# A change to a kernel

A Trainium2 kernel in raw Bass. Each change is traced through the code before it is run; then its result is given, and at the end why.

## The inputs

From the reference program:

~~~python
D_MODEL = 1024
BATCH = 1
SEQ = 512
DEPTH = 2
HEAD_DIM = 64
NSA_HEADS = 16
NSA_GROUPS = 2
NSA_HPG = NSA_HEADS // NSA_GROUPS
NSA_WIDTH = NSA_HEADS * HEAD_DIM
CMP_BLOCK = 32
CMP_STRIDE = 16
CMP_HIDDEN = 2 * HEAD_DIM
SEL_BLOCK = 64
SEL_TOPK = 8
WINDOW = 512
SEL_Q_BLOCK = 64
FOX_HEADS = 16
FOX_WIDTH = FOX_HEADS * HEAD_DIM
Q_BLOCK = 128
ROPE_THETA = 10000.0
RMS_EPS = 1e-6
NEG_INF = -1e30
FORCED_SCORE = 1e4
SPLITS = (
    NSA_WIDTH,
    3 * 2 * NSA_GROUPS * HEAD_DIM,
    3 * NSA_HEADS,
    NSA_WIDTH,
    FOX_WIDTH,
    FOX_WIDTH,
    FOX_WIDTH,
    FOX_HEADS,
    FOX_WIDTH,
    2 * D_MODEL,
)
IN_COLS = sum(SPLITS)
kernel_name = 'nsa_fox_gated_hybrid'
_drawn_inputs = setup_inputs
def setup_inputs(seed: int = 0) -> dict:
    key = jax.random.key(seed)
    ks = jax.random.split(key, 14)
    f32 = jnp.float32
    def nrm(k, shape, scale):
        return jax.random.normal(k, shape, f32) * scale
    return {
        'x': nrm(ks[0], (BATCH, SEQ, D_MODEL), 1.0),
        'norm_g': 1.0 + nrm(ks[1], (DEPTH, D_MODEL), 0.01),
        'w_in': nrm(ks[2], (DEPTH, D_MODEL, IN_COLS), D_MODEL ** -0.5),
        'b_forget': jax.random.uniform(ks[3], (DEPTH, FOX_HEADS), f32, 1.0, 5.0),
        'cmp_pe_k': nrm(ks[4], (DEPTH, CMP_BLOCK, HEAD_DIM), 0.1),
        'cmp_w1_k': nrm(ks[5], (DEPTH, CMP_BLOCK * HEAD_DIM, CMP_HIDDEN), (CMP_BLOCK * HEAD_DIM) ** -0.5),
        'cmp_w2_k': nrm(ks[6], (DEPTH, CMP_HIDDEN, HEAD_DIM), CMP_HIDDEN ** -0.5),
        'cmp_pe_v': nrm(ks[7], (DEPTH, CMP_BLOCK, HEAD_DIM), 0.1),
        'cmp_w1_v': nrm(ks[8], (DEPTH, CMP_BLOCK * HEAD_DIM, CMP_HIDDEN), (CMP_BLOCK * HEAD_DIM) ** -0.5),
        'cmp_w2_v': nrm(ks[9], (DEPTH, CMP_HIDDEN, HEAD_DIM), CMP_HIDDEN ** -0.5),
        'w_proj_nsa': nrm(ks[10], (DEPTH, NSA_WIDTH, D_MODEL), NSA_WIDTH ** -0.5),
        'w_proj_fox': nrm(ks[11], (DEPTH, FOX_WIDTH, D_MODEL), FOX_WIDTH ** -0.5),
        'w_out': nrm(ks[12], (DEPTH, D_MODEL, D_MODEL), D_MODEL ** -0.5),
        'final_g': 1.0 + nrm(ks[13], (D_MODEL,), 0.01),
    }
def setup_inputs(seed=0):
    import zlib
    import numpy as np
    out = dict(_drawn_inputs(seed))
    spreads = {}
    factors = {'norm_g': 8.0,
     'cmp_pe_k': 8.0,
     'cmp_w1_k': 2.826,
     'cmp_w2_k': 2.778,
     'cmp_pe_v': 4.951,
     'final_g': 5.485}
    for name, (base, spread) in spreads.items():
        noise = np.random.default_rng([zlib.crc32(name.encode()), seed]).standard_normal(out[name].shape)
        drawn = base * np.exp(spread * noise) if base else spread * noise
        out[name] = __import__('jax').numpy.asarray(drawn.astype(out[name].dtype))
    for name, factor in factors.items():
        out[name] = (out[name] * factor).astype(out[name].dtype)
    return out
~~~

## The kernel

This version passes the check below. Parts that the changes do not touch are left out, as marked.

~~~python
from contextlib import ExitStack
import numpy as np
import concourse.bass as bass
from concourse import mybir
F32 = mybir.dt.float32
F32R = mybir.dt.float32r
ALU = mybir.AluOpType
ACT = mybir.ActivationFunctionType
AX_X = mybir.AxisListType.X
P = 128
T = 512
D = 1024
DEPTH = 2
HD = 64
HEADS = 16
PAIRS = HEADS // 2
GROUPS = 2
KT = D // P
QT = T // P
CMP_BLOCK, CMP_STRIDE = 32, 16
N_CMP = (T - CMP_BLOCK) // CMP_STRIDE + 1
N_PAD = 32
GF = 4 * HEADS
CJ = CMP_BLOCK // 2
# ... lines 25 to 30 left out
C_G = C_KV + 3 * 2 * GROUPS * HD
C_ZA = C_G + 3 * HEADS
# ... lines 33 to 36 left out
C_ZB = C_F + HEADS
# ... lines 38 to 40 left out
KV_UNITS = [(C_KV, P), (C_KV + P, P), (C_G, 3 * HEADS), (C_F, HEADS),
# ... lines 42 to 48 left out
C_PLACE = 2 * CJ * P + 2 * HD + GROUPS * T + 2 * CJ * GROUPS * N_PAD + 4 * GROUPS * N_PAD
GAINS, PLACES = (DEPTH + 1) * KT, 2 * DEPTH * CJ
# ... lines 51 to 53 left out
    level = 0.0
    while sum(max(0.0, level - b) for b in busy) < total:
        level += 0.05
    cum, done = [], 0.0
    for b in busy:
        done += max(0.0, level - b)
        cum.append(min(total, int(done)))
    cum[-1] = total
    return cum
class Plan:
    def __init__(self, last=False):
        self.last = last
        self.slots = CYCLE_STEPS + (LAG_PV if last else 0)
        busy = [0.0] * self.slots
        for s in range(self.slots):
            for lag, costs in ((-1, (1.0, 1.0, 1.5, 2.0)), (LAG_TURN, (0.5, 1.0, 1.5, 2.0)),
                               (LAG_PV, (0.0, 0.0, 0.0, 5.6))):
                if not last or 0 <= s - lag < CYCLE_STEPS or s - lag < 0:
                    busy[s] += costs[(s - lag) % QT]
        for s, cost in ((1, 2.0), (5, 2.0), (9, 1.0), (17, 1.0)):
            busy[s] += cost
        self.cum = spread(24 * 6, busy)
        self.begin, self.end = {}, []
        for u in range(6):
            first = next(s for s in range(self.slots) if self.cum[s] > 24 * u)
            self.begin.setdefault(first, []).append(u)
            self.end.append(next(s for s in range(self.slots) if self.cum[s] >= 24 * u + 24))
class Cycle:
    def __init__(self, l, i, g, first=False, last=False, next_g=None):
        self.l, self.i, self.g, self.first, self.last = l, i, g, first, last
        self.next_g = g if next_g is None else next_g
        self.plan = Plan(last)
        self.half = l * (U_ALL // 2) + U_CYCLE // 2 + 3 * i
        self.nsa, self.fox = Pair(True, l, i, g), Pair(False, l, i, g)
    def unit(self, u):
        return self.half + u // 2, u % 2
    def step(self, s):
        if s < 0:
            return None if self.first else (Pair(False, self.l, self.i - 1, self.g), 8 + s)
        if s < 16:
            return self.nsa, s
        if s < CYCLE_STEPS:
            return self.fox, s - 16
        return None if self.last else (Pair(True, self.l, self.i + 1, self.next_g), s - CYCLE_STEPS)
class Pair:
    def __init__(self, nsa, l, i, group):
        self.nsa, self.l, self.i, self.g = nsa, l, i, group
        self.steps = 16 if nsa else 8
        self.b = 0 if nsa else 1
        self.s0 = l * S_ALL + CYCLE_STEPS * i + (0 if nsa else 16)
        self.a0 = l * A_ALL + 6 * i + (0 if nsa else 4)
        self.r = l * (2 * PAIRS) + 2 * i + (0 if nsa else 1)
        self.m = l * PAIRS + i
    def atts(self):
        if self.nsa:
            return [(h, s, 1 + s) for h in range(2) for s in range(2)]
        return [(h, h, None) for h in range(2)]
def bass_trunk(nc, x, norm_g, w_in, b_forget, pe_k, w1_k, w2_k, pe_v, w1_v, w2_v, w_nsa, w_fox,
               w_out, final_g, rope_c, rope_s, out):
    ctx = ExitStack()
    with ctx:
        scope = [ctx]
        def sb(name, shape, dt=F32):
            return scope[-1].enter_context(nc.sbuf_tensor(name, shape, dt))
        def psum(name, shape):
            return ctx.enter_context(nc.psum_tensor(name, shape, F32))
        def sem(name):
            return ctx.enter_context(nc.semaphore(name))
        u_hi = sb("u_hi", [P, KT, T], F32R)
        u_lo = sb("u_lo", [P, KT, T], F32R)
        rstd = sb("rstd", [P, T])
        w_raw = sb("w_raw", [P, 2, KT, P])
        w_hi = sb("w_hi", [P, 2, KT, P], F32R)
        w_lo = sb("w_lo", [P, 2, KT, P], F32R)
        cosT = sb("cosT", [P, T])
        sinT = sb("sinT", [P, T])
        causal = sb("causal", [P, T])
        cmp_mask = sb("cmp_mask", [P, QT, 2, N_PAD])
        ident = sb("ident", [P, P])
        ones = sb("ones", [P, P])
# ... lines 134 to 147 stand in the diff
        with ExitStack() as own_place:
            scope.append(own_place)
            y_all = [sb(f"y_all{n}", [P, PAIRS, T]) for n in range(2)]
            scope.pop()
        with ExitStack() as own_place:
            scope.append(own_place)
            m_hi = sb("m_hi", [P, KT, T], F32R)
            m_lo = sb("m_lo", [P, KT, T], F32R)
            scope.pop()
        with ExitStack() as own_place:
            scope.append(own_place)
            c_raw = sb("c_raw", [P, 2, T])
            g_th = sb("g_th", [3 * HEADS, T])
            gf_w = sb("gf_w", [P, KT, P], F32R)
            gf_low = sb("gf_low", [GF, T])
            gf = sb("gf", [GF, T])
            f_a = sb("f_a", [GF, T])
            f_b = sb("f_b", [GF, T])
            f_hi = sb("f_hi", [GF, T], F32R)
            f_lo = sb("f_lo", [GF, T], F32R)
            q_turn = sb("q_turn", [P, T])
            scope.pop()
        sb("place_of_y_and_m", [P, 2, KT, T])
        with ExitStack() as own_place:
            scope.append(own_place)
            xT = sb("xT", [P, KT, T])
            scope.pop()
        with ExitStack() as own:
            scope.append(own)
            v_pair = sb("v_pair", [P, 2, 2, QT, 2 * HD], F32R)
            o_low = sb("o_low", [HD, 2, T])
            v_fox = sb("v_fox", [P, 2, QT, 2 * HD], F32R)
            pt_hi = sb("pt_hi", [P, 2, PT_COLS], F32R)
            pt_lo = sb("pt_lo", [P, 2, PT_COLS], F32R)
            prob = sb("prob", [P, SM_RING, T])
            kf_hi = sb("kf_hi", [P, 2, T], F32R)
            kf_lo = sb("kf_lo", [P, 2, T], F32R)
            kk_hi = sb("kk_hi", [P, 2, 2, T], F32R)
            kk_lo = sb("kk_lo", [P, 2, 2, T], F32R)
            q_raw = sb("q_raw", [P, T])
            q_swap = sb("q_swap", [P, T])
            q_rope = sb("q_rope", [P, T])
            z_silu = sb("z_silu", [P, 2, T])
            z_th = sb("z_th", [P, T])
            qk_raw = sb("qk_raw", [P, T])
            pc = sb("pc", [P, 2 * QT, N_PAD])
            pc_t = sb("pc_t", [P, T], F32R)
            pc_max = sb("pc_max", [P, 2 * QT])
            pc_sum = sb("pc_sum", [P, 2 * QT])
            pc_inv = sb("pc_inv", [P, 2 * QT])
            scope.pop()
        with ExitStack() as own:
            scope.append(own)
            sb("xT_under_norm", [P, KT, T])
            squares = sb("squares", [P, 2, T])
            sq_sum = sb("sq_sum", [P, T])
            rstd_diag = sb("rstd_diag", [P, QT, P])
            c_w1 = sb("c_w1", [P, 2, CJ, P])
            c_w2 = sb("c_w2", [P, 2, HD])
            c_src = sb("c_src", [P, 2, GROUPS, T // 2])
            c_blk = sb("c_blk", [P, 2, CJ, GROUPS, N_PAD])
            c_th = sb("c_th", [P, 2, GROUPS * N_PAD])
            c_hid = sb("c_hid", [P, 2, GROUPS * N_PAD])
            scope.pop()
        with ExitStack() as own:
            scope.append(own)
            sb("xT_under_merge", [P, KT, T])
            yt_hi = [sb("yt_hi0", [P, KT, T], F32R), sb("yt_hi1", [P, KT, T], F32R)]
            yt_lo = [sb("yt_lo0", [P, KT, T], F32R)]
            m_th = sb("m_th", [P, 2, 2, T])
            yt_lo.append(sb("yt_lo1", [P, KT, T], F32R))
            m_sum = sb("m_sum", [P, 2, T])
            scope.pop()
        with ExitStack() as own:
            scope.append(own)
            sb("xT_under_ends", [P, KT, T])
            sb("norm_under_ends", [P, 4, T])
            sb("compression_under_ends", [P, C_PLACE])
            x_nat = sb("x_nat", [P, QT, D])
            o_nat = sb("o_nat", [P, QT, D])
            o_t = sb("o_t", [P, 2, T])
            gain_rows = sb("gain_rows", [P, P])
            scope.pop()
        c_pe = gains[:, GAINS:GAINS + PLACES].rearrange("p (a l j) -> p a l j", a=2, l=DEPTH)
        gf_raw = o_t[:, 0, :].rearrange("p (k c) -> p k c", k=KT)
        x_dram = nc.dram_tensor("x_scratch", [P, KT, T], F32, kind="Internal").ap()
        f_dram = nc.dram_tensor("f_scratch", [HEADS, 2, T], F32R, kind="Internal").ap()
# ... lines 235 to 355 left out
        F_ROWS, F_OWN = slice(GF // 2, GF), slice(3 * HEADS, GF)
# ... lines 357 to 360 left out
        def cycles(eng, l, body, unrolled=False):
            body(Cycle(l, 0, 0, first=True))
            if unrolled:
                for i in range(1, PAIRS - 1):
                    body(Cycle(l, i, i // (PAIRS // GROUPS)))
            else:
                with eng.Fori(1, PAIRS // GROUPS - 1) as i:
                    body(Cycle(l, i, 0))
                body(Cycle(l, PAIRS // GROUPS - 1, 0, next_g=1))
                with eng.Fori(PAIRS // GROUPS, PAIRS - 1) as i:
# ... lines 371 to 380 left out
        def gain(n, k):
            return gains[:, KT * n + k:KT * n + k + 1]
# ... lines 383 to 397 left out
        def _(sp):
# ... lines 399 to 417 left out
            for l in range(DEPTH):
# ... lines 419 to 424 left out
                for to, n in ((gf_raw[:, :, 0:3 * HEADS], 2), (gf_raw[:, :, 3 * HEADS:GF], 3)):
# ... lines 426 to 475 left out
        def _(pool):
# ... lines 477 to 484 left out
            pool.memset(past_first[:, :], 1.0).then_inc(consts, 1)
# ... lines 486 to 489 left out
            pool.affine_select(out=cmp_mask[:, :, :, :], in_=cmp_mask[:, :, :, :], compare_op=ALU.is_ge,
                               fill=NEG, base=1 - CMP_BLOCK,
                               pattern=[[P, QT], [0, 2], [-CMP_STRIDE, N_PAD]],
# ... lines 493 to 498 left out
            pool.affine_select(out=past_first[:, :], in_=past_first[:, :], compare_op=ALU.is_ge, fill=0.0,
                               base=1 - CMP_BLOCK, pattern=[[0, 1]],
                               channel_multiplier=1).then_inc(consts, 1)
            pool.memset(kcb[:, :, :], 0.0).then_inc(pads, 1)
            pool.memset(vcb[:, :, :, :].bitcast(F32), 0.0).then_inc(pads, 1)
# ... lines 504 to 517 left out
            def compressed_shift(m):
                pool.wait_ge(cmp_dve, 4 * m + 2)
                apart(pool)
                pool.tensor_tensor(pc[:, :, :], pc[:, :, :], pc_max[:, :].unsqueeze(2).broadcast_to(
                    [P, 2 * QT, N_PAD]), ALU.subtract).then_inc(cmp_pool, 1)
            def compressed_scale(m, i):
# ... lines 524 to 526 left out
                pool.tensor_tensor(inv, inv, gates[:, :, bass.ds(2 * i, 2)], ALU.mult).then_inc(cmp_pool, 1)
                pool.wait_ge(cmp_pool, 3 * m + 2)
                apart(pool)
                pool.tensor_tensor(pc[:, :, :], pc[:, :, :], pc_inv[:, :].unsqueeze(2).broadcast_to(
                    [P, 2 * QT, N_PAD]), ALU.mult).then_inc(cmp_pool, 1)
# ... lines 532 to 554 left out
            def scale_step(pair, s):
# ... lines 556 to 562 left out
                else:
                    gate = gates[:, qt, bass.ds(2 * pair.i + HEADS * branch + h, 1)]
# ... lines 565 to 587 left out
            for l in range(DEPTH):
# ... lines 589 to 594 left out
                pool.memset(c_blk[:, :, :, :, N_CMP:N_PAD].rearrange("p a j g n -> p (a j g) n"),
# ... lines 596 to 621 left out
        def _(act):
# ... lines 623 to 638 left out
            def root(n):
                act.wait_ge(var_done, n + 1)
                to = rstd_t if n == 0 else rstd
# ... lines 642 to 696 left out
            def body(cycle):
# ... lines 698 to 760 left out
                def cmp_copy():
                    act.wait_ge(cmp_turned, m + 1)
                    act.activation(pc_t[0:2 * N_PAD, :], misc[0:2 * N_PAD, :], ACT.Copy).then_inc(cmp_pt_hi, 1)
# ... lines 764 to 772 left out
            for n, src in ((0, norm_g[0]), (1, norm_g[1]), (DEPTH, final_g)):
                act.dma_start(gain_rows[KT * n:KT * n + KT, :], src.rearrange("(k p) -> k p", p=P)
                              ).then_inc(gains_landed, 16)
            for a, pe in ((0, pe_k), (1, pe_v)):
                first = P - PLACES + a * DEPTH * CJ
                act.dma_start(gain_rows[first:first + DEPTH * CJ, :], pe.rearrange("l (j a) d -> (l j) (a d)", a=2)
# ... lines 779 to 806 left out
            for qt in range(QT - 1):
                act.activation(o_nat[:, qt, :], x_nat[:, qt, :], ACT.Square,
                               accum_out=squared[:, qt:qt + 1]).then_inc(sq_summed, 1)
            for to, src in ((cosT[:, :], rope_c), (sinT[:, :], rope_s)):
                act.dma_start(to, src).then_inc(rope_landed, 16)
            with nc.allow_non_contiguous_dma(reason="16 biases per layer"):
                for first in (GF // 2, 3 * HEADS):
                    act.dma_start(b_f[first:first + HEADS, :], b_forget.rearrange("l h -> h l")
                                  ).then_inc(consts_dma, 16)
            for l in range(DEPTH):
# ... lines 817 to 819 left out
                def compression_source(a):
                    act.wait_ge(c_raw_done, 2 * l + a + 1)
                    for g in range(GROUPS):
# ... lines 823 to 826 left out
                def compression_tanh(a):
                    act.wait_ge(c_hid_mm, 2 * l + a + 1)
                    act.activation(c_th[:, a, :], turned[a][:, 0:GROUPS * N_PAD], ACT.Tanh, scale=0.5)\
# ... lines 830 to 843 left out
                act.activation(g_th[:, :], gf[0:3 * HEADS, :], ACT.Tanh, scale=0.5)\
# ... lines 845 to 903 left out
                def normed(k):
                    square(l + 1, k)
                    if l + 1 < DEPTH:
# ... lines 907 to 910 left out
                    act.activation(o_t[:, k % 2, :], xT[:, k, :], ACT.Copy, scale=gain(DEPTH, k)).then_inc(o_t_done, 1)
# ... lines 912 to 915 left out
                for k in range(KT if l + 1 < DEPTH else KT - 2):
# ... lines 917 to 921 left out
                    if l + 1 == DEPTH and k > 2 and k % 2:
                        landed_out(k - 3)
                if l + 1 < DEPTH:
                    normed(KT - 1)
            def last_piece(h, p):
                cols = T_HALF[h]
                act.wait_ge(last_x, 2 * h + p + 1)
                act.wait_ge(sq_added, (KT - 1) * (DEPTH - 1) + KT - 4 + p)
                act.activation(squares[:, p, cols], xT[:, KT - 2 + p, cols], ACT.Square).then_inc(last_sq, 1)
                act.wait_ge(o_turned, KT - 3 + p)
                act.activation(o_t[:, p, cols], xT[:, KT - 2 + p, cols], ACT.Copy, scale=gain(DEPTH, KT - 2 + p)
                               ).then_inc(last_o_t, 1)
            def last_root(h):
                act.wait_ge(var_done, DEPTH + h + 1)
                act.activation(rstd_t[:, 2 * h:2 * h + 2], rstd_t[:, 2 * h:2 * h + 2], ACT.Sqrt).then_inc(std_done, 1)
            def last_scale(h):
                qt, bank = 2 * h + 1, (scores, turned)[h][1]
                act.wait_ge(rstd_t_done, DEPTH + h + 1)
                act.wait_ge(o_copied[0], KT // 2 - 1)
                act.wait_ge(o_copied[1], KT // 2 - 1)
                act.activation(o_nat[:, qt, 0:LATE], o_nat[:, qt, 0:LATE], ACT.Copy, scale=rstd_t[:, qt:qt + 1]
                               ).then_inc(o_scaled[1], 1)
                act.wait_ge(last_turned, h + 1)
                act.activation(o_nat[:, qt, LATE:D], bank[:, 0:2 * P], ACT.Copy, scale=rstd_t[:, qt:qt + 1]
# ... lines 946 to 960 left out
        def _(dve):
# ... lines 962 to 965 left out
            def add_squares(n, k):
                if k == 0 or (n, k) == (DEPTH, KT - 1):
# ... lines 968 to 979 left out
            def variance(n):
                dve.wait_ge(sq_summed, QT - 1 + n)
                dve.wait_ge(row_squared, 2)
                to, src = (rstd_t, squared) if n == 0 else (rstd, misc)
                dve.tensor_scalar(to[:, :], src[:, :], 1.0 / D, EPS, ALU.mult, ALU.add).then_inc(var_done, 1)
            def inverse_root(n):
                dve.wait_ge(std_done, n + 1)
                to = rstd_t if n == 0 else rstd
                dve.reciprocal(to[:, :], to[:, :]).then_inc(rstd_t_done, 1)
                dve.wait_ge(rstd_t_done, n + 1)
            def diagonals(n):
                for qt in range(QT):
                    ins = dve.tensor_scalar(rstd_diag[:, qt, :], ident[:, :], rstd_t[:, qt:qt + 1], None, ALU.mult)
# ... lines 993 to 1052 left out
            def body(cycle):
# ... lines 1054 to 1126 left out
                def cmp_top():
                    dve.wait_ge(cmp_s, m + 1)
                    flat = misc[:, 0:2 * QT * N_PAD].rearrange("p (a n) -> p a n", n=N_PAD)
# ... lines 1130 to 1138 left out
                def cmp_rest():
                    dve.wait_ge(cmp_pt_hi, m + 1)
                    dve.tensor_tensor(pc_t[2 * N_PAD:P, :], misc[0:2 * N_PAD, :], pc_t[0:2 * N_PAD, :],
                                      ALU.subtract).then_inc(cmp_pt_lo, 1)
                cv = o_pair[0:N_PAD, 0:GROUPS * HD].rearrange("n (g d) -> n g d", g=GROUPS)
                def vcb_upper(places):
                    dve.wait_ge(c_out_mm, 2 * l + 2)
                    for n in places:
                        dve.tensor_scalar(vcb[N_PAD * n:N_PAD * n + N_PAD, :, n % 2, 0:HD], cv, 0.5, None,
                                          ALU.mult).then_inc(cb_ready, 1)
                def vcb_lower(places):
                    dve.wait_ge(cb_ready, CB_PARTS * l + 6)
                    for n in places:
                        dve.scalar_tensor_tensor(vcb[N_PAD * n:N_PAD * n + N_PAD, :, n % 2, HD:2 * HD], cv, 0.5,
                                                 vcb[0:N_PAD, :, 0, 0:HD], ALU.mult, ALU.subtract).then_inc(cb_ready, 1)
# ... lines 1154 to 1186 left out
            dve.tensor_copy(gains[:, 0:GAINS], misc[:, 0:GAINS]).then_inc(gains_done, 1)
# ... lines 1188 to 1197 left out
            dve.tensor_copy(gains[:, GAINS:GAINS + PLACES], misc[:, GAINS:GAINS + PLACES]).then_inc(places_done, 1)
# ... lines 1199 to 1207 left out
            dve.tensor_reduce(squared[:, QT - 1:QT], o_nat[:, QT - 1:QT, :], AX_X, ALU.add).then_inc(row_squared, 1)
            dve.wait_ge(consts, N_CONSTS)
            for l in range(DEPTH):
# ... lines 1211 to 1224 left out
                def blocks(a):
                    dve.wait_ge(c_src_done, 2 * l + a + 1)
                    dve.wait_ge(places_done, 1)
                    for n in range(CJ // 8):
                        src = c_src[:, a, :, :].rearrange("p g (m r) -> p r g m", r=8)[:, :, :, n:n + N_CMP]
                        pos = c_pe[:, a, l, 8 * n:8 * n + 8].unsqueeze(2).unsqueeze(3)
                        ins = dve.tensor_tensor(c_blk[:, a, 8 * n:8 * n + 8, :, 0:N_CMP], src,
                                                pos.broadcast_to([P, 8, GROUPS, N_CMP]), ALU.add)
                    ins.then_inc(c_blk_done, 1)
                def hidden(a):
                    dve.wait_ge(c_th_done, 2 * l + a + 1)
                    dve.scalar_tensor_tensor(c_hid[:, a, :], c_th[:, a, :], 1.0, turned[a][:, 0:GROUPS * N_PAD],
# ... lines 1237 to 1251 left out
                dve.tensor_scalar(f_a[F_ROWS, :], gf[F_ROWS, :], b_f[F_ROWS, bass.ds(l, 1)], None,
# ... lines 1253 to 1272 left out
                dve.tensor_scalar(gates[:, :, :], misc[:, 0:QT * 3 * HEADS].rearrange("p (q c) -> p q c", q=QT),
                                  0.5, 0.5, ALU.mult, ALU.add).then_inc(gates_done, 1)
                dve.wait_ge(gates_done, 2 * l + 1)
                dve.tensor_scalar(gates[:, 0, 0:HEADS], gates[:, 0, 0:HEADS], past_first[:, 0:1], None,
# ... lines 1277 to 1290 left out
                ck = scores[0][0:HD, 0:GROUPS * N_PAD].rearrange("d (g n) -> d g n", g=GROUPS)
                for h in range(2):
                    dve.tensor_scalar(kcb[own(h), :, N_PAD * h:N_PAD * h + N_PAD], ck, 0.5, None,
# ... lines 1294 to 1346 left out
                def normed(k):
                    add_squares(l + 1, k)
                    if l + 1 < DEPTH:
# ... lines 1350 to 1357 left out
                for k in range(KT if l + 1 < DEPTH else KT - 2):
# ... lines 1359 to 1361 left out
                    if l + 1 == DEPTH and k > 2 and k % 2 == 0:
                        landed_out(k - 3)
                    residual(k)
                if l + 1 < DEPTH:
# ... lines 1366 to 1371 left out
            def last_add(h):
                cols = T_HALF[h]
                dve.wait_ge(last_sq, 2 * h + 1)
                dve.wait_ge(sq_added, (KT - 1) * (DEPTH - 1) + KT - 3)
                dve.tensor_tensor(sq_sum[:, cols], sq_sum[:, cols], squares[:, 0, cols], ALU.add
                                  ).then_inc(last_added, 1)
            def last_variance(h):
                dve.wait_ge(last_summed, h + 1)
                dve.tensor_scalar(rstd_t[:, 2 * h:2 * h + 2], misc[:, 2 * h:2 * h + 2], 1.0 / D, EPS,
                                  ALU.mult, ALU.add).then_inc(var_done, 1)
            def last_inverse(h):
                dve.wait_ge(std_done, DEPTH + h + 1)
                dve.reciprocal(rstd_t[:, 2 * h:2 * h + 2], rstd_t[:, 2 * h:2 * h + 2]).then_inc(rstd_t_done, 1)
            def last_scale(h):
                qt, bank = 2 * h, (scores, turned)[h][0]
                dve.wait_ge(rstd_t_done, DEPTH + h + 1)
                dve.wait_ge(o_copied[0], KT // 2 - 1)
                dve.wait_ge(o_copied[1], KT // 2 - 1)
                dve.tensor_scalar(o_nat[:, qt, 0:LATE], o_nat[:, qt, 0:LATE], rstd_t[:, qt:qt + 1], None, ALU.mult
                                  ).then_inc(o_scaled[0], 1)
                dve.wait_ge(last_turned, h + 1)
                dve.tensor_scalar(o_nat[:, qt, LATE:D], bank[:, 0:2 * P], rstd_t[:, qt:qt + 1], None, ALU.mult
# ... lines 1394 to 1411 left out
        def _(pe):
# ... lines 1413 to 1459 left out
            def body(cycle):
# ... lines 1461 to 1510 left out
                def cmp_scores():
# ... lines 1512 to 1515 left out
                    for qt in range(QT):
                        ins = pe.matmul(misc[:, 64 * qt:64 * qt + 64], q_raw[:, P * qt:P * qt + P],
                                        kcb[:, nsa.g, :], start=True, stop=True)
                    ins.then_inc(cmp_s, 1)
                def cmp_turn():
                    pe.wait_ge(cmp_pool, 3 * nsa.m + 3)
                    apart(pe)
                    for qt in range(QT):
                        ins = pe.transpose(misc[0:2 * N_PAD, P * qt:P * qt + P],
                                           pc[:, 2 * qt:2 * qt + 2, :].rearrange("p h n -> p (h n)"), ident[:, :])
                    ins.then_inc(cmp_turned, 1)
                def cmp_values(h):
                    if h == 0:
                        pe.wait_ge(cmp_pt_lo, nsa.m + 1)
                    pe.matmul(o_pair[:, :], vcb[:, nsa.g, h, :], pc_t[:, :], start=False, stop=False)
# ... lines 1531 to 1566 left out
            for k in range(KT):
# ... lines 1568 to 1573 left out
                if k == 0:
                    pe.wait_ge(gains_landed, 16 * (DEPTH + 1))
                    pe.transpose(misc[:, 0:GAINS], gain_rows[0:GAINS, :], ident[0:GAINS, 0:GAINS]
# ... lines 1577 to 1591 left out
            pe.transpose(misc[:, GAINS:GAINS + PLACES], gain_rows[P - PLACES:P, :], ident[P - PLACES:P, P - PLACES:P]
                         ).then_inc(places_turned, 1)
            for l in range(DEPTH):
# ... lines 1595 to 1600 left out
                def hidden(a):
                    pe.wait_ge(c_blk_done, 2 * l + a + 1)
                    for j in range(CJ):
                        ins = pe.matmul(turned[a][:, 0:GROUPS * N_PAD], c_w1[:, a, j, :],
# ... lines 1605 to 1625 left out
                for i in range(QT):
                    ins = pe.transpose(misc[:, 48 * i:48 * i + 48], g_th[:, P * i:P * i + P],
                                       ident[0:3 * HEADS, 0:3 * HEADS])
# ... lines 1629 to 1638 left out
                for g in range(GROUPS):
                    ins = pe.matmul(o_pair[0:N_PAD, HD * g:HD * g + HD], c_hid[:, 1, N_PAD * g:N_PAD * g + N_PAD],
# ... lines 1641 to 1674 left out
                for k in range(KT if l + 1 < DEPTH else KT - 2):
# ... lines 1676 to 1678 left out
                    if l + 1 == DEPTH and k > 1:
                        turn_out(k - 2)
            def last_piece(h, p, first=0, last=24):
                half, cols = half0 + U_OUT // 2 + KT // 2 - 1, T_HALF[h]
                for n in range(first, last):
                    k, which = divmod(n, 3)
                    if n == 0 and h == 0:
                        pe.wait_ge(w_lo_done, 2 * half + p + 3)
                        pe.wait_ge(x_done, X_DVE + KT * (DEPTH - 1) + KT - 3 + p)
# ... lines 1688 to 1693 left out
            def last_sums(h):
                pe.wait_ge(last_added, h + 1)
                pe.wait_ge(var_done, DEPTH + h)
# ... lines 1697 to 1748 left out
~~~

## The check

Each version is built for the chip and then run in the instruction-level simulator with its race detector on. The run must end, and the outputs must be finite and agree with the reference within bounds. A version can fail by a data race, a semaphore race, a deadlock, NaN or inf, wrong values, a read of memory that it has not written, or a refusal by the build. The simulator fills memory that was never written with NaN and refuses most reads of bytes that still belong to an earlier tile.

## Change 1, to the kernel above

~~~diff
--- before.py
+++ after.py
@@ -134,14 +134,14 @@
         q_nsa = sb("q_nsa", [P, 2, T], F32R)
         q_fox = sb("q_fox", [P, 2, 2, T], F32R)
         v_raw = sb("v_raw", [P, T])
-        past_first = sb("past_first", [P, 1])
-        gains = sb("gains", [P, GAINS + PLACES])
-        squared = sb("squared", [P, QT])
-        rstd_t = sb("rstd_t", [P, QT])
-        b_f = sb("b_f", [P, DEPTH])
-        gates = sb("gates", [P, QT, 3 * HEADS])
         kcb = sb("kcb", [P, GROUPS, 2 * N_PAD])
         vcb = sb("vcb", [P, GROUPS, 2, P], F32R)
+        gains = sb("gains", [P, GAINS + PLACES])
+        norm_small = sb("norm_small", [P, 2 * QT])
+        squared, rstd_t = norm_small[:, 0:QT], norm_small[:, QT:2 * QT]
+        small = sb("small", [P, 8])
+        b_f, past_first = small[:, 0:DEPTH], small[:, DEPTH:DEPTH + 1]
+        gates = sb("gates", [P, QT, 3 * HEADS])
         row_max = sb("row_max", [P, SM_RING])
         row_sum = sb("row_sum", [P, SM_RING])
         row_inv = sb("row_inv", [P, SM_RING])
~~~

### Trace

1. The hunk, line by line. The separate `past_first`, `squared`, `rstd_t` and `b_f` tensors go. `kcb` [P,2,64] and `vcb` [P,2,2,128] are declared earlier, shapes and dtypes unchanged. `gains` keeps its shape. `norm_small` [P,8] gives `squared` columns 0:4 and `rstd_t` columns 4:8. `small` [P,8] gives `b_f` columns 0:2 and `past_first` column 2. `gates` keeps its shape but is declared later. No semaphore, wait, PSUM bank or instruction changes.

2. Do the views overlap? With QT = 4, `norm_small[:, 0:QT]` covers bytes 0–15 and `norm_small[:, QT:2 * QT]` bytes 16–31. With DEPTH = 2, `b_f` covers bytes 0–7 of `small` and `past_first` bytes 8–11. They are disjoint in every partition, and each view has its old width: 4, 4, 2, 1.

3. Do the names still work as views? The uses include `squared[:, qt:qt + 1]`, `to[:, :]`, `rstd_t[:, 2 * h:2 * h + 2]`, `past_first[:, :]`, `past_first[:, 0:1]`, `b_f[first:first + HEADS, :]` and `b_f[F_ROWS, bass.ds(l, 1)]`. All are two-dimensional slices of a two-dimensional view. The kernel already slices a view again: `gf_raw[:, :, 3 * HEADS:GF]` and `c_pe[:, a, l, ...]`. For `bass.ds`, `l` comes from `range(DEPTH)`, so it is the integer 0 or 1. Column `l` of `b_f` is column `l` of `small`.

4. Is any column read before it is written? ACT writes `squared` columns 0, 1 and 2 through `accum_out` for `range(QT - 1)`; DVE writes column 3 with `tensor_reduce`. `variance(0)` reads all four after `sq_summed >= QT - 1 + 0 = 3` and `row_squared >= 2`, then writes all of `rstd_t`. The Sqrt and reciprocal work in place behind `var_done` and `std_done`. Columns 3:8 of `small` have no name, so no instruction reads them through a view.

5. Could the packing create a race? In `norm_small`, ACT's squares and DVE's variance now share a tensor, but the bytes differ, and the variance waits for the squares anyway. At the end, `last_variance(0)` writes `rstd_t` columns 0:2 and `last_variance(1)` columns 2:4; these ranges moved together by 16 bytes, and `squared` is not named there.

6. In `small`, the Pool `memset` and `affine_select` of `past_first` write bytes 8–11 while two ACT-queue DMAs may write `b_f` rows 32–47 and 48–63, bytes 0–7. Nothing printed orders the two groups. Is that a conflict? Each DMA names two elements per row and the Pool names one, so no byte is common. The small-transfer read-modify-write in the Trainium skill's page "DMA: Bandwidth & Descriptors" is given as a line-rate condition below 512 B, without saying that neighbouring bytes are touched. The old code already has unordered neighbours in one tensor: ACT's column 2 and DVE's column 3 of `squared`. The check works on accesses, which stay disjoint.

7. Operand rules. All starts are multiples of 4 bytes in fp32, as SBUF operands need. Scalar operands such as `rstd_t[:, qt:qt + 1]` remain [P,1] with dim 0 stepping one tensor row. Partition starts are unchanged: `F_ROWS` is 32:64. The row pitch of `small` is now 8 elements, and dim 0 of each view carries it. Moving `kcb` and `vcb` changes only addresses; both stay outside the overlays.

8. Space. The fixed part is u 32768, rstd 2048, weights 24576, cos/sin/causal 6144, mask 1024, ident and ones 1024, q and v 14336, kcb and vcb 2560, giving 84480. The y/m place makes 117248. The merge scope adds 16384 + 65536 + 8192 + 4096, giving 211456. `gains` 352 and `gates` 768 make 212576, and the two new tensors 64 make 212640. Against 208 KiB = 212992, 352 bytes remain for three ring rows. `SM_RING` is left out, but `prob` at 2048 bytes per slot limits it to 17 or so: about 204 bytes, or 288 if each is padded to 32. That fits.

9. The attention scope depends on the unseen `PT_COLS`. The change is 64 bytes against 44 unpadded (+20), or against 128 when padded to 32 (−64). The ends scope adds 94720 − 512 + 512 − 2560 by a rough count; corrected: 16384 + 8192 + 30208 + 16384 + 16384 + 2048·2 + 512 = 92160, below the merge scope's 94208.

10. Weighing: no instruction or wait moves, every view is disjoint and the part of it that is read is written before, and the space holds. The riskiest new neighbourhood is the `b_f` DMA beside the Pool's `past_first` writes, closed by `small[:, 0:DEPTH], small[:, DEPTH:DEPTH + 1]`. The forecast is that the version passes.

Verdict before the run: it passes the check (chance of passing: 94 in 100).

### Result

The version passed the check.

## Why change 1 passed

A near version was refused by the build:

~~~text
AssertionError: ran out of SBUF while allocating tensor m_sum (dt.float32[128, 2, 512]); need 4096B, have 4064B (base=225280, top=229344)
  line 1747, in kernel: bass_trunk(nc, *args)
  line 220, in bass_trunk: m_sum = sb("m_sum", [P, 2, T])
  line 117, in sb: return scope[-1].enter_context(nc.sbuf_tensor(name, shape, dt))
~~~

From that version to this one:

~~~diff
--- before.py
+++ after.py
@@ -137,14 +137,13 @@
         kcb = sb("kcb", [P, GROUPS, 2 * N_PAD])
         vcb = sb("vcb", [P, GROUPS, 2, P], F32R)
-        past_first = sb("past_first", [P, 1])
         gains = sb("gains", [P, GAINS + PLACES])
-        squared = sb("squared", [P, QT])
-        rstd_t = sb("rstd_t", [P, QT])
-        b_f = sb("b_f", [P, DEPTH])
+        norm_small = sb("norm_small", [P, 2 * QT])
+        squared, rstd_t = norm_small[:, 0:QT], norm_small[:, QT:2 * QT]
+        small = sb("small", [P, 8])
+        b_f, past_first = small[:, 0:DEPTH], small[:, DEPTH:DEPTH + 1]
         gates = sb("gates", [P, QT, 3 * HEADS])
         row_max = sb("row_max", [P, SM_RING])
         row_sum = sb("row_sum", [P, SM_RING])
         row_inv = sb("row_inv", [P, SM_RING])
-        sb("up_to_the_next_kilobyte", [P, 16])
         with ExitStack() as own_place:
             scope.append(own_place)
~~~

The tightest place is space. In the merge scope `m_sum = sb("m_sum", [P, 2, T])` comes last and needs 4096 bytes. In the near version it finds base=225280 and top=229344, so 4064 bytes, 32 too few.

The versions differ in that version's `up_to_the_next_kilobyte` (64 bytes) and in four separate tensors against two. The four hold 4+16+16+8 = 44 bytes, or 128 if each is padded to 32 bytes; `norm_small` and `small` hold 64. This version is therefore lower by 108−64 = 44 bytes, or by 192−64 = 128 if padded. Either exceeds 32, leaving 12 or 96 bytes spare after `m_sum`. The messages do not show which padding holds.

The rule, from the message, is that the persistent tensors plus the largest overlay must end by the printed top. The kernel before the change has neither the filler nor the grouping: at 44 or 128 bytes it sits 64 bytes below the near version and fits too.

The data stays right because `norm_small[:, 0:QT], norm_small[:, QT:2 * QT]` and `small[:, 0:DEPTH], small[:, DEPTH:DEPTH + 1]` are disjoint, and no wait moved.

The trace in hindsight. The forecast was right. Step 8 decided it, with steps 2 to 4 for the views. Step 8 is false in one figure: "Against 208 KiB = 212992, 352 bytes remain". The top is 229344, which is 224 KiB less 32; with a little over 16 KiB reserved that leaves about 212,800, so under 200 by the same sum. Its 288 bytes of padded rings would not fit in that; "That fits" holds only because the real rings are smaller. That step rested on the unseen `SM_RING`, and step 9 on `PT_COLS`.

Step 10 put the main risk at "the `b_f` DMA beside the Pool's `past_first` writes"; the near run shows the tight place was `m_sum`. The pass settles both scopes' space and finds no race in step 6's accesses. Whether a short DMA disturbs neighbouring bytes on the chip is not run.

To carry over. When small persistent tensors are merged, split, padded or added in a kernel whose overlays nearly fill SBUF, total the bytes up to the last tensor of the largest overlay, with and without per-tensor padding, and check that the merged views are disjoint.
